# A change to a kernel

A Trainium2 kernel in raw Bass. Each change is traced through the code before it is run; then its result is given, and at the end why.

## The inputs

From the reference program:

~~~python
D_MODEL = 2048
BATCH = 1
SEQ = 256
DEPTH = 1
HEAD_DIM = 128
A_HEADS = 12
DILATED_PATTERNS = ((128, 1), (512, 4), (2048, 16))
B_HEADS = 8
M_HEADS = 4
M_HEAD_DIM = 256
MEM_LEN = 256
A_WIDTH = A_HEADS * HEAD_DIM
B_WIDTH = B_HEADS * HEAD_DIM
M_WIDTH = M_HEADS * M_HEAD_DIM
N_BRANCH = 3
BLK = 128
REL_BUCKETS = 32
REL_MAX_DIST = 2048
EPS = 1e-6
IN_WIDTHS = (A_WIDTH, A_WIDTH, A_WIDTH, A_WIDTH,
             B_WIDTH, B_WIDTH, B_WIDTH, B_WIDTH, B_HEADS,
             M_WIDTH, M_WIDTH, N_BRANCH * D_MODEL)
IN_COLS = 4 * A_WIDTH + 4 * B_WIDTH + B_HEADS + 2 * M_WIDTH + N_BRANCH * D_MODEL
kernel_name = "hybrid_gated_dilated_fox_memory_block"
_drawn_inputs = setup_inputs
def setup_inputs(seed: int = 0) -> dict:
    key = jax.random.key(seed)
    ks = jax.random.split(key, 20)
    f32 = jnp.float32
    def gain(k, shape):
        return 1.0 + 0.02 * jax.random.normal(k, shape, f32)
    return {
        "x": jax.random.normal(ks[0], (BATCH, SEQ, D_MODEL), f32),
        "mem": jax.random.normal(ks[1], (BATCH, MEM_LEN, D_MODEL), f32),
        "norm_g": gain(ks[2], (DEPTH, D_MODEL)),
        "mem_norm_g": gain(ks[3], (DEPTH, D_MODEL)),
        "w_in": jax.random.normal(ks[4], (DEPTH, D_MODEL, IN_COLS), f32) * D_MODEL ** -0.5,
        "b_forget": jnp.linspace(2.0, 6.0, B_HEADS, dtype=f32)[None]
                    + 0.1 * jax.random.normal(ks[5], (DEPTH, B_HEADS), f32),
        "b_gate": 0.02 * jax.random.normal(ks[6], (DEPTH, N_BRANCH, D_MODEL), f32),
        "rel_bias": 0.1 * jax.random.normal(ks[7], (REL_BUCKETS, A_HEADS), f32),
        "q_norm_a": gain(ks[8], (DEPTH, HEAD_DIM)),
        "k_norm_a": gain(ks[9], (DEPTH, HEAD_DIM)),
        "q_norm_b": gain(ks[10], (DEPTH, HEAD_DIM)),
        "k_norm_b": gain(ks[11], (DEPTH, HEAD_DIM)),
        "q_norm_m": gain(ks[12], (DEPTH, M_HEAD_DIM)),
        "k_norm_m": gain(ks[13], (DEPTH, M_HEAD_DIM)),
        "w_mem_kv": jax.random.normal(ks[14], (DEPTH, D_MODEL, 2 * M_WIDTH), f32) * D_MODEL ** -0.5,
        "w_proj_a": jax.random.normal(ks[15], (DEPTH, A_WIDTH, D_MODEL), f32) * A_WIDTH ** -0.5,
        "w_proj_b": jax.random.normal(ks[16], (DEPTH, B_WIDTH, D_MODEL), f32) * B_WIDTH ** -0.5,
        "w_proj_m": jax.random.normal(ks[17], (DEPTH, M_WIDTH, D_MODEL), f32) * M_WIDTH ** -0.5,
        "w_out": jax.random.normal(ks[18], (DEPTH, D_MODEL, D_MODEL), f32) * D_MODEL ** -0.5,
    }
def setup_inputs(seed=0):
    import zlib
    import numpy as np
    out = dict(_drawn_inputs(seed))
    spreads = {}
    factors = {'norm_g': 8.0,
     'mem_norm_g': 8.0,
     'b_gate': 8.0,
     'rel_bias': 8.0,
     'q_norm_a': 8.0,
     'k_norm_a': 8.0,
     'q_norm_b': 8.0,
     'k_norm_b': 8.0,
     'q_norm_m': 8.0,
     'k_norm_m': 8.0}
    for name, (base, spread) in spreads.items():
        noise = np.random.default_rng([zlib.crc32(name.encode()), seed]).standard_normal(out[name].shape)
        drawn = base * np.exp(spread * noise) if base else spread * noise
        out[name] = __import__('jax').numpy.asarray(drawn.astype(out[name].dtype))
    for name, factor in factors.items():
        out[name] = (out[name] * factor).astype(out[name].dtype)
    return out
~~~

## The kernel

This version passes the check below. Parts that the changes do not touch are left out, as marked.

~~~python
import math
import numpy as np
import concourse.bass as bass
from concourse import mybir
from concourse.alu_op_type import AluOpType as ALU
F32 = mybir.dt.float32
F32R = mybir.dt.float32r
ACT = mybir.ActivationFunctionType
AX = mybir.AxisListType
P = 128
D = 2048
S = 256
TT = S // P
KT = D // P
CW = 512
A_HEADS, B_HEADS, M_HEADS, HD, MD = 12, 8, 4, 128, 256
AW, BW, MW = A_HEADS * HD, B_HEADS * HD, M_HEADS * MD
B0 = 4 * AW
F0 = B0 + 4 * BW
M0 = F0 + B_HEADS
G0 = M0 + 2 * MW
EPS = 1e-6
MASKED = 1e30
LK = 4
X_COLS = (0, 256, 512, 1024, 1536, 2048)
U_X = (None, None, 1, 3, 3)
U_SUMX = ((4, 0, 1024), (6, 1024, 512), (7, 1536, 512)), ((3, 0, 1024), (5, 1024, 512), (7, 1536, 512))
UK = 2
RING = 4
CU = KT // UK
BODY_U = 4 * CU
PROJ_K = (MW // P, AW // P, BW // P)
MERGE_U = 3 * CU + sum(PROJ_K) // UK
M_GROUPS = MW // CW
A_GROUPS = AW // CW
B_GROUPS = BW // CW
AB_GROUPS = A_GROUPS + B_GROUPS
GROUPS = M_GROUPS + AB_GROUPS
LAST_M = M_GROUPS
NCH = D // CW
OZ_M, OZ_A, OZ_B = 0, PROJ_K[0], PROJ_K[0] + PROJ_K[1]
SEG = 3 * P
S_SCORES = 1
S_PV = 14
U_Z = (2, 3)
U_LOGITS = (3, 5)
U_PROBS = (4, 6)
U_OZ = (17, 18)
U_SQ = (10, 18)
U_NORM = (13, 21)
U_TURN = (15, 23)
U_SCALE = 22
U_BIAS = 28
U_CROW = (27, 28)
U_FORGET = (30, 31)
L_TURN = (11, 15)
U_PROBT = 9
U_PCOPY = 14
L_PROBT = 8
# ... lines 60 to 66 stand in the diff
U_MERGED_SPLIT = (13, 14)
U_GAINS = 12
U_MEM_TURN = (8, 11, 14, 17)
U_MEM_SPLIT = (20, 21, 24, 25, 26, 27, 30, 31)
U_MEM_SQ = (11, 12)
U_LAST_MIX, U_LAST_TURN, L_LAST_TURN, U_LAST_SPLIT = (1, 2), 3, 5, (9, 10)
OUT_RUNS = ((0, 0, 12), (1, 0, 12), (0, 12, KT), (1, 12, KT), (2, 0, KT), (3, 0, KT))
OUT_UNITS = [(n, k) for n, k0, k1 in OUT_RUNS for k in range(k0, k1, UK)]
OUT_END = [max(s for s, (m, _) in enumerate(OUT_UNITS) if m == n) + 1 for n in range(D // CW)]
U_RESULT = ((15, 15), (18, 19), (26, 27))
U_STORE = (18, 21, 29)
U_V = (27, 28)
U_GATHER = (14, 17)
U_GATHER_LATER = ((8, 11), (13, 16))
def last_use(slot, n):
    return max(x for x in range(n) if x % RING == slot)
def fixed(n, value):
    return isinstance(n, int) and n == value
def hybrid_block(nc, x, mem, norm_g, mem_norm_g, w_in, b_forget, b_gate, rel_bias,
                 q_norm_a, k_norm_a, q_norm_b, k_norm_b, q_norm_m, k_norm_m,
                 w_mem_kv, w_proj_a, w_proj_b, w_proj_m, w_out, consts, onehot, out):
    def sb(name, shape, dt=F32):
        return nc.alloc_sbuf_tensor(name, shape, dt)
    hT = [sb("hT_hi", [P, KT, S], F32R), sb("hT_lo", [P, KT, S], F32R)]
    mT = [sb("mT_hi", [P, KT, S], F32R), sb("mT_lo", [P, KT, S], F32R)]
    ozT = [sb("ozT_hi", [P, sum(PROJ_K), S], F32R), sb("ozT_lo", [P, sum(PROJ_K), S], F32R)]
    raw = sb("w_raw", [P, RING, LK, CW])
    whi = sb("w_hi", [P, RING, UK, CW], F32R)
    wlo = sb("w_lo", [P, RING, UK, CW], F32R)
    group = sb("group", [P, 8 * 1024])
    def part(at, n):
        return group[:, at:at + n]
    qT = part(0, 1024).rearrange("p (t b s) -> p t b s", t=TT, b=4)
    kT = part(1024, 1024).rearrange("p (i t b s) -> p t b i s", i=4, t=TT, b=4)
    v_sb = part(2048, 1024).rearrange("p (t c) -> p t c", t=TT)
    silz = part(3072, 1024).rearrange("p (t c) -> p t c", t=TT)
    qn = part(4096, 1024).rearrange("p (t c) -> p t c", t=TT)
    probs = part(5120, 4 * SEG).rearrange("p (h c) -> p h c", h=4)
    probs_m = part(5120, 1024).rearrange("p (h t c) -> p h t c", h=2, t=TT)
    bias = part(5120 + 4 * SEG, 4 * SEG).rearrange("p (h c) -> p h c", h=4)
    squares32 = part(5120 + 4 * SEG, 1024)
    prob_blocks = {"m": 4 * TT, "ab": 4 * 3}
    prob_flat = {k: part(5120, n * P) for k, n in prob_blocks.items()}
    prob_squares = {k: part(5120 + 4 * SEG, n * P) for k, n in prob_blocks.items()}
    prob_blocks["last"], prob_flat["last"], prob_squares["last"] = 4 * 3, prob_flat["ab"], part(0, 4 * SEG)
    oz_squares = part(5120, 1024)
    last_squares = part(2048, 1024)
    oz_landed = part(3 * 1024, 1024).rearrange("p (i t b s) -> p t b i s", i=4, t=TT, b=4)
    gx_rows = part(0, P)[0:KT]
    x_sb = part(2 * D, 2 * D).rearrange("p (t d) -> p t d", t=TT)
    split_q, split_k, split_v, split_p = ([o[:, at:at + 4].rearrange("p k s -> p (k s)") for o in ozT]
                                          for at in (12, 16, 20, 24))
    first_q, first_k = [q[:, 0:512] for q in split_q], split_k
# ... lines 120 to 126 stand in the diff
    cT = part(6144 + S, S)[0:B_HEADS]
    gates = [part(at, 1024).rearrange("p (t c) -> p t c", t=TT) for at in (4096, 1024, 2048)]
    merged, product = silz, qn
    gate_b = part(5120 + 4 * SEG, 3 * CW).rearrange("p (i c) -> p i c", i=3)
    res = [part(0, 1024), part(1024, 1024), part(5120, 1024), part(5120 + 4 * SEG, 1024)]
    res = [r.rearrange("p (t c) -> p t c", t=TT) for r in res]
    cst = sb("cst", [P, P + S + S])
    ident = cst[:, 0:P]
    tri = cst[:, P:P + S]
    causal = cst[:, P + S:P + 2 * S]
    oh = sb("oh", [33, SEG])
    rel = sb("rel", [33, A_HEADS])
    dvec = oh[0:A_HEADS, :]
    vec_rows = sb("vec_rows", [8 + KT, P])
    gains = sb("gains", [P, 8])
    gq = sb("gq", [P, AB_GROUPS + 2])
    gcur = sb("gcur", [P, 1])
    wf = sb("wf", [P, KT, B_HEADS])
    wf_both = ozT[0][:, 0, 0:KT * 2 * B_HEADS].rearrange("p (k h) -> p k h", k=KT)
    wf_hi, wf_lo = wf_both[:, :, 0:B_HEADS], wf_both[:, :, B_HEADS:]
    bf = sb("bf", [P, B_HEADS])
    ls = [sb(f"ls{i}", [P, TT, B_HEADS]) for i in range(8)]
    ccol = sb("ccol", [P, TT, B_HEADS])
    half = sb("half", [P, 8])
    gx = sb("gx", [P, KT])
    gm = sb("gm", [P, KT])
    sqx = sb("sqx", [P, TT, 3])
    ssx = sb("ssx", [P, 4])
    msx = sb("msx", [P, 4])
    rsx = sb("rsx", [P, 4])
    msm = sb("msm", [P, TT])
    hrx = sb("hrx", [P, TT])
    ss = sb("ss", [P, 8])
    ms = sb("ms", [P, 8])
    rs = sb("rs", [P, 8])
    rmin = sb("rmin", [P, 8])
    den = sb("den", [P, 8])
    inv = sb("inv", [P, 8])
    spare = sb("spare", [P, 2])
    rden = sb("rden", [P, 8])
    rel_dram = nc.dram_tensor("rel_by_distance", (A_HEADS, SEG), F32, kind="Internal").ap()
    crow_dram = nc.dram_tensor("forget_sums", (B_HEADS, S), F32, kind="Internal").ap()
    bias_dram = nc.dram_tensor("bias_tiles", (AB_GROUPS, P, 4, SEG), F32, kind="Internal").ap()
    turn_dram = [nc.dram_tensor(f"turned_{n}", (P, 4, 256), F32, kind="Internal").ap() for n in ("q", "k", "oz")]
    prob_dram = {k: nc.dram_tensor("turned_probs_" + k, (P, 4, n * 32), F32, kind="Internal").ap()
                 for k, n in prob_blocks.items()}
    means_dram = nc.dram_tensor("mem_means", (4, TT, 32), F32, kind="Internal").ap()
    mem_dram = [nc.dram_tensor(f"turned_mem_{c}", (P, 4, 256), F32, kind="Internal").ap() for c in range(4)]
    acc = [[nc.alloc_psum_tensor(f"acc{c}{t}", [P, CW], F32) for t in range(TT)] for c in range(2)]
    side = [nc.alloc_psum_tensor(f"side{i}", [P, CW], F32) for i in range(4)]
    x_banks = side + acc[1] + side[0:2]
    def x_bank(k):
        return (acc[1][0] if k == 1 else x_banks[k // 2])[:, k % 2 * S:k % 2 * S + S]
    sem = nc.alloc_semaphore
    load_in = [sem(f"load_in{i}") for i in range(RING)]
    x_in = [sem(f"x_in{i}") for i in range(len(U_X))]
    first_tile_in, first_half_in = [sem(f"first_tile_in{i}") for i in range(UK)], sem("first_half_in")
    g_in, vec_in, rel_in, mem_in = sem("g_in"), sem("vec_in"), sem("rel_in"), [sem(f"mem_in{i}") for i in range(2)]
    ident_in, cst_in = sem("ident_in"), sem("cst_in")
    bf_in, wf_in = sem("bf_in"), sem("wf_in")
    hi_done, lo_done, unit_used = sem("hi_done"), sem("lo_done"), sem("unit_used")
    tail_done = sem("tail_done")
    chunk_taken = sem("chunk_taken")
    scores_done, logits_done, probs_done = sem("scores_done"), sem("logits_done"), sem("probs_done")
    probT_copied, pv_done = sem("probT_copied"), sem("pv_done")
    mq_hi, mq_lo, mk_hi, mk_lo = sem("mq_hi"), sem("mq_lo"), sem("mk_hi"), sem("mk_lo")
    mv_hi, mv_lo, mp_hi, mp_lo = sem("mv_hi"), sem("mv_lo"), sem("mp_hi"), sem("mp_lo")
    inv_done, rden_done, oz_done = sem("inv_done"), sem("rden_done"), sem("oz_done")
    oz_turned, oz_out, oz_in = sem("oz_turned"), sem("oz_out"), sem("oz_in")
    oz_hi, oz_lo = sem("oz_hi"), sem("oz_lo")
    m_turned, m_out, m_in = sem("m_turned"), sem("m_out"), sem("m_in")
    squares, sums, means, roots = sem("squares"), sem("sums"), sem("means"), sem("roots")
# ... lines 199 to 206 left out
    pre = {n: sem("pre_" + n) for n in (
        "half rel gains gxT gx gm sumx0 sumx1 sumx meanx rootx halfx xT x_hi x_lo wf_hi wf_lo dvec dvec_sb dvec_out w_hi w_lo "
        "summ meanm means_out means_in rootm mem_turned mem_out mem_back0 mem_back1 mem_back2 mem_back3 mT_hi mT_lo "
# ... lines 210 to 227 left out
    def x_cols(b):
        return slice(X_COLS[b], X_COLS[b + 1])
    block = nc.Block()
    with block as block:
        @block.sync
        def _(sp):
            sp.dma_start(ident, consts[:, 0:P]).then_inc(ident_in, 16)
            sp.dma_start(gx_rows, norm_g.rearrange("l (k p) -> (l k) p", p=P)).then_inc(g_in, 16)
            def load(view, col, k, slot):
                sp.dma_start(raw[:, slot], view[:, k:k + LK, bass.ds(col, CW)]).then_inc(load_in[slot], 16)
            def mem_half(i):
                cols = slice(i * D // 2, (i + 1) * D // 2)
                sp.dma_start(mem_sb[:, :, cols], mem_v[:, :, cols]).then_inc(mem_in[i], 16)
            def sp_x(b):
                sp.dma_start(x_sb[:, :, x_cols(b)], x_v[:, :, x_cols(b)]).then_inc(x_in[b], 16)
            def loads(chunks, u0, before, beside=None):
                i = 0
                for view, col, tiles in chunks:
                    for k in range(0, tiles, LK):
                        slot = i % RING
                        if i >= RING:
                            sp.wait_ge(lo_done, u0 + 2 * (i - RING) + 2)
                        elif before is not None:
                            sp.wait_ge(lo_done, u0 + 2 * (last_use(slot, before) - before) + 2)
                        if before is None and i == 0:
                            sp.dma_start(raw[:, 0, 1], view[:, 1, bass.ds(col, CW)]).then_inc(first_tile_in[1], 16)
                            sp_x(1)
                            sp.dma_start(raw[:, 0, UK:], view[:, UK:LK, bass.ds(col, CW)]).then_inc(load_in[0], 16)
                            sp_x(2)
                        elif before is None and i == 1:
                            sp.dma_start(raw[:, 1, 0:UK], view[:, k:k + UK, bass.ds(col, CW)])\
                              .then_inc(first_half_in, 16)
                            sp.dma_start(raw[:, 1, UK:], view[:, k + UK:k + LK, bass.ds(col, CW)])\
                              .then_inc(load_in[1], 16)
                            sp_x(3)
                            sp_x(4)
                        else:
                            load(view, col, k, slot)
                        if before is None and i == 3:
                            sp.wait_ge(pre["gx"], 1)
                            mem_half(0)
                        if before is None and i == 5:
                            mem_half(1)
                            sp.dma_start(cst[:, P:], consts[:, P:]).then_inc(cst_in, 16)
                        if beside is not None:
                            beside(i)
                        i += 1
            def spread(dram, tile, signal):
                for i in range(4):
                    rows = slice(32 * i, 32 * i + 32)
                    sp.dma_start(dram[:, i].rearrange("(j p) n -> p j n", j=4),
                                 tile[rows].rearrange("p (j n) -> p j n", j=4)).then_inc(signal, 16)
            def gather(tile, dram, signal):
                sp.dma_start(tile, dram.rearrange("p i n -> p (i n)")).then_inc(signal, 16)
            def turn_write(norm, w):
                sp.wait_ge(turned, norm + 1)
                spread(turn_dram[w], squares32, turn_out)
            def turn_read(g, norm, w):
                sp.wait_ge(turn_out, 64 * norm + 64)
                if w and fixed(g, 0):
                    sp.wait_ge(pre["mem_turned"], 4)
                    sp.wait_ge(pre["summ"], TT)
                elif w:
                    sp.wait_ge(scores_done, 2 * g)
                gather((squares32, part(1024, 1024))[w], turn_dram[w], (qT_in, kT_in)[w])
            def prob_turn(kind, a, i):
                if i == L_PROBT:
                    sp.wait_ge(prob_turned, a + 1)
                    spread(prob_dram[kind], prob_squares[kind], prob_out)
                if i == L_PROBT + 1:
                    sp.wait_ge(prob_out, 64 * a + 64)
                    gather(prob_squares[kind], prob_dram[kind], prob_in)
            def oz_turn(a, i):
                if i == L_OZT:
                    sp.wait_ge(oz_turned, a + 1)
                    spread(turn_dram[2], oz_squares, oz_out)
                if i == L_OZT + 1:
                    sp.wait_ge(oz_out, 64 * a + 64)
                    gather(part(3 * 1024, 1024), turn_dram[2], oz_in)
            def merged_turn(n, i):
                if i == L_MERGEDT:
                    sp.wait_ge(m_turned, n + 1)
                    spread(turn_dram[2], oz_squares, m_out)
                if i == L_MERGEDT + 1:
                    sp.wait_ge(m_out, 64 * n + 64)
# ... lines 313 to 319 stand in the diff
                sp.wait_ge(pre["summ"], TT)
                if c == 3:
                    sp.wait_ge(pre["mT_lo"], 4)
                gather(mem_landed[c], mem_dram[c], pre[f"mem_back{c}"])
            def after_m(g):
                return isinstance(g, int) and 2 <= g <= LAST_M + 1
            def body(kind, g, b, u0, before):
                def beside(i):
                    if fixed(g, 0):
                        if i in (7, 8, 10):
                            mem_write((7, 8, 10).index(i))
                        if i == 10:
                            mem_read(0)
                    else:
                        prob_turn("m" if after_m(g) else "ab", g - 1, i)
                    if i == L_TURN[0]:
                        turn_write(2 * g, 0)
                    if i == L_TURN[0] + 1:
                        turn_read(g, 2 * g, 0)
                    if fixed(g, 0):
                        if i == 12:
                            mem_write(3)
                            mem_read(1)
                        if i == 13:
                            mem_read(2)
                    if i == L_TURN[1]:
                        turn_write(2 * g + 1, 1)
                        turn_read(g, 2 * g + 1, 1)
                        if fixed(g, 0):
                            mem_read(3)
                    if not fixed(g, 0):
                        oz_turn(g - 1, i)
                loads([(w, c, KT) for w, c in body_chunks(kind, b)], u0, before, beside)
            body("a", 0, 0, 0, None)
            for b in range(M_GROUPS):
                body("m", b + 1, b, (b + 1) * BODY_U, 2 * CU)
            ab0 = M_GROUPS * BODY_U
            for b in range(1, A_GROUPS):
                body("a", b + M_GROUPS, b, ab0 + b * BODY_U, 2 * CU)
            with sp.Fori(A_GROUPS, AB_GROUPS) as b:
                body("b", b + M_GROUPS, b, ab0 + b * BODY_U, 2 * CU)
            def merge(n, first, u0, before):
                c = (n - first) * CW
                views = [(w_in_v[:, :, G0 + i * D:], KT) for i in (2, 0, 1)]
                views += [(w_pm, PROJ_K[0]), (w_pa, PROJ_K[1]), (w_pb, PROJ_K[2])]
                def beside(i):
                    if fixed(n, 0):
                        prob_turn("last", GROUPS - 1, i)
                        oz_turn(GROUPS - 1, i)
                    else:
                        merged_turn(n - 1, i)
                loads([(w[:, :, first * CW:], c, tiles) for w, tiles in views], u0, before, beside)
            m0 = GROUPS * BODY_U
            merge(0, 0, m0, 2 * CU)
            with sp.Fori(1, NCH) as n:
                merge(n, 1, m0 + n * MERGE_U, MERGE_U // 2)
            def last_turn(i):
                if i == L_LAST_TURN:
                    sp.wait_ge(m_turned, NCH)
                    spread(turn_dram[2], last_squares, m_out)
                if i == L_LAST_TURN + 1:
                    sp.wait_ge(m_out, 64 * NCH)
                    gather(part(3 * 1024, 1024), turn_dram[2], m_in)
            loads([(w_o[:, k0:k1], n * CW, k1 - k0) for n, k0, k1 in OUT_RUNS], m0 + NCH * MERGE_U, MERGE_U // 2,
                  last_turn)
        @block.gpsimd
        def _(pool):
            pool.memset(half[:], -0.5).then_inc(pre["half"], 1)
            pool.wait_ge(pre["half"], 1)
            pool.memset(rel[32:33, :], 1.0).then_inc(pre["rel"], 1)
            pool.wait_ge(pre["xT"], 6)
            pool.dma_start(rel[0:32, :], rel_bias).then_inc(rel_in, 16)
            pool.dma_start(oh[:], onehot).then_inc(rel_in, 16)
            for i, (g, n) in enumerate(((q_norm_a, 1), (k_norm_a, 1), (q_norm_b, 1), (k_norm_b, 1),
                                        (q_norm_m, 2), (k_norm_m, 2))):
                row = i if n == 1 else 4 + 2 * (i - 4)
                pool.dma_start(vec_rows[row:row + n], g.rearrange("l (h p) -> (l h) p", p=P)).then_inc(vec_in, 16)
            pool.dma_start(vec_rows[8:], mem_norm_g.rearrange("l (k p) -> (l k) p", p=P)).then_inc(vec_in, 16)
            pool.dma_start(bf[:], b_forget.to_broadcast([P, B_HEADS])).then_inc(bf_in, 16)
            pool.wait_ge(pre["rel"], 1)
            pool.wait_ge(pre["meanx"], 1)
            pool.tensor_tensor(rsx[:, 0:2], msx[:, 0:2], half[:, 0:2], ALU.pow).then_inc(pre["rootx"], 1)
            for i in range(2 * M_GROUPS + 2):
                pool.wait_ge(means, i + 1)
                n = 8 if i < 2 else 4
                pool.tensor_tensor(rs[:, 0:n], ms[:, 0:n], half[:, 0:n], ALU.pow).then_inc(roots, 1)
                if i == 1:
                    pool.wait_ge(pre["meanm"], 1)
                    pool.wait_ge(pre["rootx"], 1)
                    with nc.allow_non_contiguous_dma(reason="256 words, once"):
                        for b in range(4):
                            pool.dma_start(means_dram[b].rearrange("t s -> s t"), msx[32 * b:32 * b + 32, 2:4])\
                                .then_inc(pre["means_out"], 16)
                        pool.wait_ge(pre["means_out"], 64)
                        pool.dma_start(msm[:], means_dram.rearrange("(j i) t s -> (i t s) j", j=TT))\
                            .then_inc(pre["means_in"], 16)
                    pool.wait_ge(pre["means_in"], 16)
                    pool.tensor_tensor(rsx[:, 2:4], msm[:], half[:, 0:2], ALU.pow).then_inc(pre["rootm"], 1)
            with pool.Fori(2 * M_GROUPS + 2, 2 * GROUPS) as i:
                pool.wait_ge(means, i + 1)
                pool.tensor_tensor(rs[:], ms[:], half[:], ALU.pow).then_inc(roots, 1)
        @block.scalar
        def _(act):
            def hi(u0, s, lc, before=BODY_U):
                ld = s // 2
                slot = ld % RING
                if fixed(u0, 0) and s == 0:
                    for j in range(UK):
                        token_hi(j)
                        act.wait_ge(first_tile_in[j], 16)
                        act.activation(whi[:, 0, j], raw[:, 0, j], ACT.Copy)\
                           .then_inc(hi_done if j else pre["w_hi"], 1)
                    return
                if fixed(u0, 0) and s == 2:
                    act.wait_ge(first_half_in, 16)
                else:
                    act.wait_ge(load_in[slot], 16 * lc[slot] + 16 * (ld // RING + 1))
                if s >= RING:
                    act.wait_ge(unit_used, u0 + s - RING + 1)
                elif not fixed(u0, 0):
                    act.wait_ge(unit_used, u0 + last_use(s, before) - before + 1)
                act.activation(whi[:, s % RING], raw[:, slot, UK * (s % 2):UK * (s % 2) + UK], ACT.Copy)\
                   .then_inc(hi_done, 1)
            act.dma_start(x_sb[:, :, x_cols(0)], x_v[:, :, x_cols(0)]).then_inc(x_in[0], 16)
            view, col = body_chunks("a", 0)[0]
            act.dma_start(raw[:, 0, 0], view[:, 0, col:col + CW]).then_inc(first_tile_in[0], 16)
            act.wait_ge(pre["half"], 1)
            act.activation(spare[:, 0:1], half[:, 0:1], ACT.Tanh)
            def token_hi(k):
                act.wait_ge(pre["gx"], 1)
                act.wait_ge(pre["xT"], k // 2 + 1)
                act.activation(hT[0][:, k], x_bank(k), ACT.Copy, scale=gx[:, k:k + 1]).then_inc(pre["x_hi"], 1)
            def gather_bias(g, piece):
                c0, n, d0 = ((0, 2 * P, 0), (P, P, 2 * P))[piece]
                src = bass.AP(rel_dram.tensor, g * 4 * SEG + P - 1 + c0, [[SEG, 4], [-1, P], [1, n]])
                act.dma_start(bias_dram[g, :, :, d0:d0 + n].rearrange("p h c -> h p c"), src).then_inc(bias_out, 16)
            def beside_first(s):
                for i, (u, c0, n) in enumerate(U_SUMX[0]):
                    if s == u:
                        act.wait_ge(pre["xT"], (c0 + n) // 256)
                        xr = x_sb[:, 0, c0:c0 + n]
                        act.activation(xr, xr, ACT.Square, accum_out=sqx[:, 0, i:i + 1]).then_inc(pre["sumx0"], 1)
                if s in U_MEM_SQ:
                    t = U_MEM_SQ.index(s)
                    act.wait_ge(*(pre["summ"], t) if t else (pre["sumx1"], 3))
                    for i in range(2):
                        act.wait_ge(mem_in[i], 16)
                    act.activation(waste, mem_sb[:, t], ACT.Square, accum_out=ssx[:, 2 + t:3 + t])\
                       .then_inc(pre["summ"], 1)
                if s == 4:
                    with nc.allow_non_contiguous_dma(reason="eight columns, once"):
                        act.dma_start(wf[:], w_in_v[:, :, F0:F0 + B_HEADS]).then_inc(wf_in, 16)
                if s in U_MEM_SPLIT:
                    n = U_MEM_SPLIT.index(s)
                    c = n // 2
                    act.wait_ge(pre["gm"], 1)
                    act.wait_ge(pre[f"mem_back{c}"], 16)
                    landed = mem_landed[c].rearrange("p (i b u) -> p b i u", i=4, b=4)
# ... lines 478 to 488 left out
                if s == 11:
                    act.wait_ge(pre["dvec"], 1)
                    act.activation(dvec, side[2][0:A_HEADS, 0:SEG], ACT.Copy).then_inc(pre["dvec_sb"], 1)
# ... lines 492 to 496 left out
                if s in U_GATHER:
                    if s == U_GATHER[0]:
                        act.wait_ge(pre["dvec_out"], 16)
                    gather_bias(0, U_GATHER.index(s))
# ... lines 501 to 503 left out
            def beside_second(s):
                if s in U_CROW:
                    i = U_CROW.index(s)
                    act.wait_ge(*((turn_out, 64 * 4) if i else (oz_out, 64)))
                    act.wait_ge(pre["crow_out"], 16)
                    rows = crow_dram[4 * i:4 * i + 4].rearrange("(o h) c -> o h c", o=1)
                    act.dma_start((probs, bias)[i][:, :, 0:S], rows.to_broadcast([P, 4, S]))\
# ... lines 511 to 534 left out
            def scale_q(kind, g):
                act.wait_ge(qT_in, 16 * g + 16)
                act.wait_ge(pre["gains"], 1)
                if fixed(g, 0):
                    act.wait_ge(pre["mem_turned"], 4)
# ... lines 540 to 573 left out
            def split_late(g, s):
                if s == U_QSPLIT:
# ... lines 576 to 580 left out
                if s == U_KSPLIT:
                    act.wait_ge(kT_in, 16 * g + 16)
                    act.activation((first_k if fixed(g, 0) else late_k)[0], part(1024, 1024), ACT.Copy).then_inc(mk_hi, 1)
            def split_qkv(g, s):
                if s == U_QSPLIT:
# ... lines 586 to 588 left out
                if s == U_KSPLIT:
                    act.wait_ge(kT_in, 16 * g + 16)
                    act.activation(split_k[0], part(1024, 1024), ACT.Copy).then_inc(mk_hi, 1)
                if s == U_VSPLIT:
# ... lines 593 to 595 left out
            def attention(kind, a, k0, s):
                if s in U_PROBS:
                    exps(kind, a, U_PROBS.index(s))
                if kind == "m" and s == U_PSPLIT:
# ... lines 600 to 603 left out
                if s - later in U_SPLIT:
                    split_oz(k0, a, U_SPLIT.index(s - later))
            def body(kind, g, b, lc, attn):
                u0 = g * BODY_U
                for s in range(BODY_U):
# ... lines 609 to 614 left out
                    else:
                        if s in U_Z:
                            z_post(attn[1], U_Z.index(s))
# ... lines 618 to 620 left out
                    if fixed(g, 1):
                        beside_second(s)
                        for i in range(1, A_GROUPS):
                            if s in U_GATHER_LATER[i - 1]:
                                gather_bias(i, U_GATHER_LATER[i - 1].index(s))
# ... lines 626 to 661 left out
            def merge(n, attn):
                lc = [base[s] + n * merge_l[s] for s in range(RING)]
                for s in range(MERGE_U):
                    hi(m0 + n * MERGE_U, s, lc, BODY_U if attn else MERGE_U)
                    if attn:
                        if s in U_Z:
                            z_post(attn[1], U_Z.index(s))
                        attention(*attn, s)
                    elif s in U_MERGED_SPLIT:
                        merged_split(n - 1, U_MERGED_SPLIT.index(s))
# ... lines 672 to 696 left out
            for s in range(NCH * CU):
                hi(u0, s, lc, MERGE_U)
                if s in U_LAST_SPLIT:
                    merged_split(NCH - 1, U_LAST_SPLIT.index(s))
                if s in U_STORE:
                    n = U_STORE.index(s)
# ... lines 703 to 709 left out
        def _(dve):
# ... lines 711 to 817 left out
                        if kind == "m":
                            if j:
                                continue
                            i, c0, n, ps = 2 * step + t, step * MD, MD, side[step][:, t * MD:(t + 1) * MD]
                        else:
                            h = 2 * step + j
                            i, c0, n = 2 * h + 1 - t, h * HD, HD
                            ps = side[step][:, j * S + t * P:j * S + (t + 1) * P]
                        o = dve.scalar_tensor_tensor(silz[:, t, c0:c0 + n], ps, rden[:, i:i + 1],
                                                     silz[:, t, c0:c0 + n], ALU.mult, ALU.mult)
                o.then_inc(oz_done, 1)
            def turn_oz(a):
                dve.wait_ge(oz_done, 2 * a + 2)
                if not fixed(a, 0):
                    dve.wait_ge(oz_out, 64 * a)
                dve.transpose(oz_squares.rearrange("p (j n s) -> p n j s", j=4, s=32),
                              silz.rearrange("p t (b j s) -> p (t b) j s", b=4, j=4)).then_inc(oz_turned, 1)
            def split_oz(k0, a, t):
                dve.wait_ge(oz_hi, 2 * a + t + 1)
                hi, lo = (o[:, bass.ds(k0, 4), t * P:(t + 1) * P].rearrange("p b (i s) -> p b i s", i=4) for o in ozT)
                dve.tensor_tensor(lo, oz_landed[:, t], hi.bitcast(F32), ALU.subtract).then_inc(oz_lo, 1)
            def attention(kind, a, k0, s):
                if s in U_LOGITS:
                    logits(kind, a, U_LOGITS.index(s))
                if s == U_PROBT:
                    turn_probs("last" if fixed(a, GROUPS - 1) else kind, a)
                if s == U_PCOPY:
                    order_probs("last" if fixed(a, GROUPS - 1) else kind, a)
                    half_inverse(kind, a)
                if kind == "m" and s == U_PSPLIT:
                    dve.wait_ge(mp_hi, a)
                    low(split_p, part(5120, 1024)).then_inc(mp_lo, 1)
                later = M_LATER if kind == "m" else 0
                if s - later in U_OZ:
                    gate_output(kind, a, U_OZ.index(s - later))
                if s - later == U_OZT:
                    turn_oz(a)
                later = 2 if kind == "m" else 0
                if s - later in U_SPLIT:
                    split_oz(k0, a, U_SPLIT.index(s - later))
            def low(pair, src):
                return dve.tensor_tensor(pair[1], src, pair[0].bitcast(F32), ALU.subtract)
            def split_late(g, s):
                if s == U_QSPLIT:
                    dve.wait_ge(mq_hi, g + 1)
                    low(first_q if fixed(g, 0) else late_q, part(512, 512)).then_inc(mq_lo, 1)
                if s == U_KSPLIT:
                    dve.wait_ge(mk_hi, g + 1)
                    low(first_k if fixed(g, 0) else late_k, part(1024, 1024)).then_inc(mk_lo, 1)
            def split_qkv(g, s):
                if s == U_QSPLIT:
                    dve.wait_ge(mq_hi, g + 1)
                    low(split_q, part(0, 1024)).then_inc(mq_lo, 1)
                if s == U_KSPLIT:
                    dve.wait_ge(mk_hi, g + 1)
                    low(split_k, part(1024, 1024)).then_inc(mk_lo, 1)
                if s == U_VSPLIT:
                    dve.wait_ge(mv_hi, g)
                    low(split_v, part(2048, 1024)).then_inc(mv_lo, 1)
            def forget_bias(i):
                tile = (probs, bias)[i]
                for h in range(4):
                    hh = 4 * i + h
                    o = dve.scalar_tensor_tensor(tile[:, h, 2 * P:], tile[:, h, 0:P], ccol[:, 0, hh:hh + 1],
                                                 causal[:, P:], ALU.subtract, ALU.add)
                o.then_inc(pre["fbias"], 1)
                dve.wait_ge(pre["fbias"], 2 * i + 1)
                for h in range(4):
                    hh = 4 * i + h
                    o = dve.scalar_tensor_tensor(tile[:, h, 0:2 * P], tile[:, h, 0:2 * P], ccol[:, 1, hh:hh + 1],
                                                 causal[:, 0:2 * P], ALU.subtract, ALU.add)
# ... lines 889 to 899 stand in the diff
                for i, (u, c0, n) in enumerate(U_SUMX[1]):
                    if s == u:
                        token_squares(i, c0, n)
                if s == 8:
                    dve.wait_ge(pre["sumx0"], 3)
                    dve.wait_ge(pre["sumx1"], 3)
                    dve.reduce_sum(ssx[:, 0:2], sqx[:], AX.X).then_inc(pre["sumx"], 1)
                    dve.wait_ge(pre["sumx"], 1)
                    dve.tensor_scalar(msx[:, 0:2], ssx[:, 0:2], 1.0 / D, EPS, ALU.mult, ALU.add)\
                       .then_inc(pre["meanx"], 1)
                if s == U_GAINS:
                    dve.wait_ge(pre["dvec"], 1)
                    dve.tensor_copy(gains[:], side[2][:, SEG:SEG + 8])
                    dve.tensor_copy(gm[:], side[2][:, SEG + 8:SEG + 8 + KT]).then_inc(pre["gm"], 1)
                    dve.wait_ge(pre["gm"], 1)
                    for i in range(AB_GROUPS):
                        c = 0 if i < A_GROUPS else 2
                        dve.scalar_tensor_tensor(gq[:, i:i + 1], gains[:, c:c + 1], -HD ** -0.5,
                                                 gains[:, c + 1:c + 2], ALU.mult, ALU.mult)
                    dve.scalar_tensor_tensor(gq[:, AB_GROUPS:], gains[:, 4:6], -MD ** -0.5, gains[:, 6:8],
                                             ALU.mult, ALU.mult).then_inc(pre["gains"], 1)
                if s == 13:
                    dve.wait_ge(pre["summ"], TT)
                    dve.tensor_scalar(msx[:, 2:4], ssx[:, 2:4], 1.0 / D, EPS, ALU.mult, ALU.add)\
                       .then_inc(pre["meanm"], 1)
                if s == 13:
                    dve.wait_ge(pre["rootx"], 1)
                    dve.tensor_scalar(hrx[:], rsx[:, 0:2], 0.5, None, ALU.mult).then_inc(pre["halfx"], 1)
                if s == 12:
                    dve.wait_ge(pre["wf_hi"], 1)
                    dve.tensor_tensor(wf_lo, wf[:], wf_hi.bitcast(F32), ALU.subtract).then_inc(pre["wf_lo"], 1)
                if s in U_MEM_TURN:
                    mem_turn(U_MEM_TURN.index(s))
                if s in U_MEM_SPLIT:
                    n = U_MEM_SPLIT.index(s)
                    c = n // 2
                    dve.wait_ge(pre["mT_hi"], n + 1)
                    landed = mem_landed[c].rearrange("p (i b u) -> p b i u", i=4, b=4)
                    for b in (n % 2 * 2, n % 2 * 2 + 1):
                        k = 4 * c + b
                        hi, lo_ = (m[:, k].rearrange("p (i u) -> p i u", i=4) for m in mT)
                        o = dve.scalar_tensor_tensor(lo_, landed[:, b], gm[:, k:k + 1], hi.bitcast(F32),
                                                     ALU.mult, ALU.subtract)
                    o.then_inc(pre["mT_lo"], 1)
                if s == 17:
                    dve.wait_ge(pre["fbT"], 1)
                    dve.tensor_copy(fbT, side[0][0:2 * B_HEADS, 0:S]).then_inc(pre["fbT_sb"], 1)
                if s == 19:
                    dve.wait_ge(pre["fb"], 1)
                    dve.wait_ge(bf_in, 16)
                    both = side[1][:, 0:TT * 2 * B_HEADS].rearrange("p (t w h) -> p t w h", t=TT, w=2)
                    for t in range(TT):
                        o = dve.scalar_tensor_tensor(ls[1][:, t], both[:, t, 1], rsx[:, t:t + 1], bf[:],
                                                     ALU.mult, ALU.add)
                    chain("vb", 1, o)
                    for t in range(TT):
                        o = dve.scalar_tensor_tensor(ls[0][:, t], both[:, t, 0], rsx[:, t:t + 1], ls[1][:, t],
                                                     ALU.mult, ALU.add)
                    chain("v0", 1, o)
                    chain("v1", 1, dve.tensor_scalar(ls[1][:], ls[0][:], -1.0, None, ALU.mult))
                    dve.tensor_tensor(ls[2][:], ls[0][:], ls[1][:], ALU.min).then_inc(pre["vneg"], 1)
                if s == 21:
                    dve.wait_ge(pre["e"], 1)
                    dve.tensor_scalar(ls[4][:], ls[3][:], 1.0, None, ALU.add).then_inc(pre["u"], 1)
                if s == 23:
                    dve.wait_ge(pre["ln"], 1)
                    chain("log1p", 1, dve.tensor_scalar(ls[1][:], ls[4][:], -1.0, None, ALU.add))
                    chain("log1p", 2, dve.tensor_tensor(ls[2][:], ls[3][:], ls[1][:], ALU.subtract))
                    chain("log1p", 3, dve.reciprocal(ls[6][:], ls[4][:]))
                    chain("log1p", 4, dve.tensor_tensor(ls[1][:], ls[2][:], ls[6][:], ALU.mult))
                    chain("log1p", 5, dve.tensor_tensor(ls[2][:], ls[1][:], ls[5][:], ALU.add))
                    chain("log1p", 6, dve.tensor_scalar(ls[6][:], ls[0][:], 0.0, None, ALU.min))
# ... lines 972 to 978 left out
            def beside_second(s):
                if s in U_FORGET:
                    i = U_FORGET.index(s)
# ... lines 982 to 985 left out
            def body(kind, g, attn, b=None):
                u0 = g * BODY_U
                for s in range(BODY_U):
# ... lines 989 to 1018 left out
                    if s in U_V:
                        t = U_V.index(s)
# ... lines 1021 to 1055 left out
            def merge(n, attn):
                u0, c = m0 + n * MERGE_U, c0 + 6 * n
                for s in range(MERGE_U):
# ... lines 1059 to 1064 left out
                    else:
# ... lines 1066 to 1069 left out
                        if s in U_MERGED_SPLIT:
                            merged_split(n - 1, U_MERGED_SPLIT.index(s))
# ... lines 1072 to 1112 left out
            for s in range(NCH * CU):
                lo(u0, s)
                if s in U_LAST_MIX:
                    mix_last(NCH - 1, U_LAST_MIX.index(s), c - 1)
                if s == U_LAST_TURN:
                    turn_merged(NCH - 1, last_squares)
                if s in U_LAST_SPLIT:
                    merged_split(NCH - 1, U_LAST_SPLIT.index(s))
                for n, at in enumerate(U_RESULT):
                    for t in range(TT):
                        if s == at[t]:
# ... lines 1124 to 1127 left out
        def _(pe):
            def passes(s, x_pair, k, j, t, banks, first, last):
                tok = slice(t * P, (t + 1) * P)
# ... lines 1131 to 1147 left out
            def scores(kind, a, step):
# ... lines 1149 to 1164 left out
                else:
# ... lines 1166 to 1168 left out
                    for h in (2 * step, 2 * step + 1):
                        for n, (x, y) in enumerate(((0, 0), (0, 1), (1, 0))):
                            pe.matmul(side[h][:, 0:S], q2[x][:, h], k2[y][:, :, h], start=n == 0, stop=n == 2)
                        o = pe.matmul(side[h][:, S:SEG], qT[:, 0, h], kT[:, 0, h], start=True, stop=True)
                o.then_inc(scores_done, 1)
            def pv(kind, a, step):
# ... lines 1175 to 1188 left out
                else:
                    for j in range(2):
                        h = 2 * step + j
                        cols = slice(h * HD, (h + 1) * HD)
# ... lines 1193 to 1227 left out
            def beside_first(s):
# ... lines 1229 to 1240 left out
                if s == 9:
# ... lines 1242 to 1245 left out
                    pe.transpose(side[2][:, SEG:SEG + 8 + KT], vec_rows[:], ident[0:8 + KT, 0:8 + KT])
                    pe.matmul(side[2][0:A_HEADS, 0:SEG], rel[:], oh[:], start=True, stop=True)\
# ... lines 1248 to 1320 left out
def shape_constants():
# ... lines 1322 to 1325 left out
    onehot = np.zeros((33, SEG), np.float32)
    for j in range(SEG):
# ... lines 1328 to 1354 left out
~~~

## The check

Each version is built for the chip and then run in the instruction-level simulator with its race detector on. The run must end, and the outputs must be finite and agree with the reference within bounds. A version can fail by a data race, a semaphore race, a deadlock, NaN or inf, wrong values, a read of memory that it has not written, or a refusal by the build. The simulator fills memory that was never written with NaN and refuses most reads of bytes that still belong to an earlier tile.

## Change 1, to the kernel above

~~~diff
--- before.py
+++ after.py
@@ -60,7 +60,7 @@
 L_OZT = 13
 L_MERGEDT = 6
 U_OZT = 19
-U_QSPLIT, U_KSPLIT, U_VSPLIT, U_PSPLIT = 24, 29, 30, 15
+U_QSPLIT, U_KSPLIT, U_VSPLIT, U_PSPLIT = 24, 31, 30, 15
 M_LATER = 3
 U_SPLIT = (26, 27)
 U_MERGEDT = 4
@@ -120,7 +120,7 @@
     late_q = [m[:, 0:2].rearrange("p k s -> p (k s)") for m in mT]
     late_k = [m[:, 4:8].rearrange("p k s -> p (k s)") for m in mT]
     mem_sb = part(0, 2 * D).rearrange("p (t c) -> p t c", t=TT)
-    mem_squares = part(5120, 1024)
+    mem_squares = [part(at, 1024) for at in (5120, 5120 + 4 * SEG, 5120, 5120)]
     mem_landed = [part(at, 1024) for at in (2048, 3072, 5120, 3072)]
     waste = part(3 * D, D)
     fbT = part(6144, S)[0:2 * B_HEADS]
@@ -313,7 +313,7 @@
                     gather(part(3 * 1024, 1024), turn_dram[2], m_in)
             def mem_write(c):
                 sp.wait_ge(pre["mem_turned"], c + 1)
-                spread(mem_dram[c], mem_squares, pre["mem_out"])
+                spread(mem_dram[c], mem_squares[c], pre["mem_out"])
             def mem_read(c):
                 sp.wait_ge(pre["mem_out"], 64 * (4 if c == 2 else c + 1))
                 sp.wait_ge(pre["mem_turned"], 4 if c else 2)
@@ -889,11 +889,11 @@
                 o.then_inc(pre["fbias"], 1)
             def mem_turn(c):
                 dve.wait_ge(mem_in[c // 2], 16)
-                if c:
+                if c > 1:
                     dve.wait_ge(pre["mem_out"], 64 * c)
                 cols = slice(c * 512, (c + 1) * 512)
                 for t in range(TT):
-                    o = dve.transpose(mem_squares.rearrange("p (j b t s) -> p t b j s", j=4, b=4, t=TT)[:, t],
+                    o = dve.transpose(mem_squares[c].rearrange("p (j b t s) -> p t b j s", j=4, b=4, t=TT)[:, t],
                                       mem_sb[:, t, cols].rearrange("p (b j s) -> p b j s", b=4, j=4))
                 o.then_inc(pre["mem_turned"], 1)
             def beside_first(s):
~~~

### Trace

1. The hunks in order.
   - Hunk 1: `U_KSPLIT` moves from 29 to 31. It touches the unit in which ACT and DVE split k, through `kT_in`, `mk_hi` and `mk_lo`.
   - Hunk 2: `mem_squares` becomes a list with starts 5120, 6656, 5120, 5120. It touches `group`.
   - Hunk 3: `mem_write(c)` spreads `mem_squares[c]`, counting on `pre["mem_out"]`.
   - Hunk 4: `mem_turn(c)` waits on `mem_out` only for c > 1, and its transposes write `mem_squares[c]`.

2. Hunk 1: does unit 31 still exist, and can it block? `CU` = 16/2 = 8 and `BODY_U` = 32, so units run 0 to 31 and 31 is the last. In `split_late` ACT waits `kT_in` at `16 * g + 16`; SP issues that gather at chunk i = 15 once `turned` is 2g+2, which follows `U_TURN[1]` = 23. DVE then waits `mk_hi` g+1. In body 0, unit 31 also has the last memory split, needing `mem_back3`. Its read needs `mT_lo` 4, and the fourth entry of `U_MEM_SPLIT` is unit 25, so no cycle shows. The next reader visible is the score stage at `S_SCORES = 1` of the following body. Its waits are left out; the semaphore targets themselves are unchanged.

3. Hunk 2, shapes and bounds. Each entry is 1024 words. 5120 + 4 * 384 = 6656, so entry 1 is words 6656 to 7679 of the 8192 in `group`. The rearrangement j=4, b=4, t=2, s=32 makes 1024, as before, and DVE transposing SBUF to SBUF is unchanged. No space is added.

4. Hunk 3: can the shared count on `mem_out` now be met by the wrong spreads? Spreads 0 and 1 may be in flight together, so 64 could mix their increments.
   - `mem_turn(2)` waits for 128. Spread 2 cannot be issued before `mem_turned` is 3, so 128 means spreads 0 and 1 are both whole.
   - At i = 10 `mem_write(2)` comes before `mem_read(0)`. Its wait for `mem_turned` 3 already implies 128, so the wait for 64 is not met by a mixture at that point.
   - `mem_read(1)` at i = 12 follows `mem_write(3)`, whose `mem_turned` 4 implies 192.
   
   The counts hold.

5. Hunk 4: without the wait, does turn 1 overwrite turn 0 before it is read? No: 5120 to 6143 and 6656 to 7679 are disjoint. Turn 2 returns to 5120 after its wait for 128.

6. Who else uses words 6656 to 7679 around unit 11? `x_sb` covers 4096 to 8191, with token tile 1 at 6144 to 8191. The square sums for that tile are DVE work in units 3, 5 and 7, and DVE at unit 8 waits `sumx0` and `sumx1` at 3. ACT's first-tile squares stay in 4096 to 6143. `squares32` has exactly these words too, but its first turn is at unit 15, and DVE's wait for 128 at unit 14 covers the spread's read.

7. The remaining name is `waste = part(3 * D, D)`, words 6144 to 8191. ACT writes all of it in units 11 and 12: `act.activation(waste, mem_sb[:, t], ACT.Square, ...)`. Entry 1 lies wholly inside; the old address ended at 6144, exactly where `waste` starts. `U_MEM_TURN` = (8, 11, 14, 17), so DVE writes entry 1 at unit 11. Is there an order between them?
   - DVE before ACT: ACT's t = 0 waits `sumx1` 3, reached by DVE at unit 7, and both `mem_in`; t = 1 waits `summ` 1, which ACT raises itself. `hi` at s = 11 and 12 waits `unit_used` 8 and 9, which concerns earlier units. None names `mem_turned` 2.
   - ACT before DVE: `mem_turn(1)` now waits only `mem_in[0]` 16. DVE's wait `pre["summ"], TT` stands at unit 13, after the turn. A wait of the unit's weight split on `hi_done` could cover ACT's conversion of unit 11, but not the square pass of unit 12.
   
   So two engines write the same 1024 words unordered. The Trainium architecture page says that engines run in parallel and synchronize only through semaphores.

8. The consequence continues on SP: `mem_write(1)` at i = 8 waits only `mem_turned` 2, then reads these words by DMA. ACT's second pass may still be writing them. Squares instead of turned memory could reach `mem_dram[1]`, making finite wrong values as a secondary effect. The second use, `mem_landed[1]` at 3072, does not depend on the new address.

9. Weighing: hunk 1 and the semaphore counts raise no visible failure. The overlap of entry 1 with `waste` has no ordering edge in either direction, arises in body 0 on every run, and is met before any output comparison. The forecast is a data race between DVE's second memory transpose, or the spread reading it, and ACT's square writes; wrong values rank behind it.

Verdict before the run: it fails with a data race (chance of passing: 4 in 100).

### Result

The version failed with a data race.

~~~text
RaceCondition: Single-core race (core 0)
WRITE(group) without proper synchronization with prior op WRITE(group) which is Activation instruction #38, but this WRITE is only synchronized with Activation instructions through #37.
Prior Instruction I-983 : ACT Activation wait:S[mem_in1]>=16 out=[dt.float32@group_set+6144:[[8192, 128], [1, 2048]], dt.float32@ssx_set+2:[[4, 128], [1, 1]]] in=[dt.float32@group_set:[[8192, 128], [1, 2048]], 0, 1, 0] func=ActivationFunctionType.Square  update:S[pre_summ]++1
Current Instruction I-2529 : DVE StreamTranspose wait:S[mem_in0]>=16 out=[dt.float32@group_set+6656:[[8192, 128], [64, 4], [256, 4], [1, 32]]] in=[dt.float32@group_set+512:[[8192, 128], [1, 512]]] 
~~~

## Trying a fix

Step 7 found it: I-983, ACT's Square into `group` words 6144 to 8191, is unordered with I-2529, DVE's transpose into 6656. Turn 1 needs `summ` at `TT`. Step 4's wait for 64 also leaves spread 1's increments unordered; the patch has `mem_read(0)` wait for 128.

~~~diff
--- before.py
+++ after.py
@@ -316,5 +316,5 @@
                 spread(mem_dram[c], mem_squares[c], pre["mem_out"])
             def mem_read(c):
-                sp.wait_ge(pre["mem_out"], 64 * (4 if c == 2 else c + 1))
+                sp.wait_ge(pre["mem_out"], 64 * (4 if c == 2 else max(c + 1, 2)))
                 sp.wait_ge(pre["mem_turned"], 4 if c else 2)
                 sp.wait_ge(pre["summ"], TT)
@@ -890,4 +890,6 @@
             def mem_turn(c):
                 dve.wait_ge(mem_in[c // 2], 16)
+                if c == 1:
+                    dve.wait_ge(pre["summ"], TT)
                 if c > 1:
                     dve.wait_ge(pre["mem_out"], 64 * c)
~~~

Both square passes now end before turn 1 writes words 6656 to 7679, and spread 1 follows that turn. The printed ACT waits through unit 12 need only loads up to i = 6 and `unit_used` 9, so no cycle shows. The count 128 covers spreads 0 and 1, and spread 2 follows both. The remaining risks are a left-out use of entry 1's words, a left-out wait, or a fault from the later `U_KSPLIT`. Chance of passing: 82 in 100.

The patched version passed the check.

The patched version ran with no race and no deadlock; by the code it is the wait for `summ` that ends the reported race, and the 128 has no part in it. The patched version was not run on a chip. It cures the fault and keeps both addresses, but turn 1 loses its overlap with the square passes. "need only" is false: ACT also waits for `pre["dvec"]` and both `mem_in`. "unordered" is too broad: `mem_turned` 3 puts spread 1 before the read's wait, though nothing puts it after spread 0. No run tested the 128 or `U_KSPLIT` alone.

## Why change 1 failed

The rule, from the Trainium skill's architecture page: engines run in parallel and only semaphores order them. Before the change `mem_squares = part(5120, 1024)` ended at 6144, where `waste` begins, so turn 1 and the square passes needed no order. The new address needs an order against both passes, since each writes all of `waste`; the patch gives it by `summ` at `TT`.

On a chip both engines would write the same words with nothing between, and SP's spread, which waits only `mem_turned`, could send squares to `mem_dram[1]`: likely finite wrong values, not run.

The trace in hindsight. Step 7 decided it, and the message bears it out with the t = 0 pass as the prior write.

Step 4 holds by values: SP's wait for `mem_turned` 3 before `mem_read(0)` implies 128. For a wait at 64, though, spread 1's increments follow neither the wait nor the increments of spread 0. The old wait in `mem_turn(1)` had put them after the latter. No run shows whether the check would refuse the 64.

Step 2 leaned on left-out score waits, and step 7 guessed at a `hi_done` wait in DVE's unlisted split. The message settles that no wait covers #38. The patched version keeps `U_KSPLIT` at 31 and passed, so the move does no harm there. The wrong values of step 8 were not run; in the patched version spread 1 follows both square passes through turn 1.

To carry over. When a scratch buffer gets a second address, list every named view over the new words, including throwaway outputs such as `waste`, and look for an order, by a wait or an explicit drain, between each write or read of them, on any engine or by DMA, and the new accesses. If a wait is dropped too, recheck each count on the semaphore whose increments that wait kept apart.
